# A change to a kernel

A Trainium2 kernel in raw Bass. Each change is traced through the code before it is run; then its result is given, and at the end why.

## The inputs

From the reference program:

~~~python
D_MODEL = 2048
BATCH = 1
SEQ = 256
DEPTH = 2
N_HEADS = 32
HEAD_DIM = 64
SWA_KV_HEADS = 4
SWA_WINDOW = 128
Q_BLOCK = 128
NSA_KV_HEADS = 4
CMP_LEN = 32
CMP_STRIDE = 16
CMP_HIDDEN = 512
SEL_LEN = 64
SEL_TOPK = 16
NSA_WINDOW = 512
D_FF = 5632
CONV_WIDTH = 3
RMS_EPS = 1e-6
MASK_VALUE = -1e30
FORCE_VALUE = 1e30
N_MIXERS = 2
N_SWA_LAYERS = (DEPTH + 1) // 2
N_NSA_LAYERS = DEPTH // 2
SWA_IN = N_HEADS * HEAD_DIM + 2 * SWA_KV_HEADS * HEAD_DIM
NSA_IN = N_HEADS * HEAD_DIM + 6 * NSA_KV_HEADS * HEAD_DIM + 3 * N_HEADS
F32 = jnp.float32
kernel_name = 'hybrid_swa_sink_nsa_convffn'
_drawn_inputs = setup_inputs
def setup_inputs(seed: int = 0) -> dict:
    key = jax.random.key(seed)
    ks = iter(jax.random.split(key, 32))
    def rnd(shape, scale):
        return jax.random.normal(next(ks), shape, jnp.float32) * scale
    HD = N_HEADS * HEAD_DIM
    return {
        'x': rnd((BATCH, SEQ, D_MODEL), 1.0),
        'norm_g': 1.0 + rnd((DEPTH, 4, D_MODEL), 0.02),
        'swa_w_in': rnd((N_SWA_LAYERS, D_MODEL, SWA_IN), D_MODEL ** -0.5),
        'swa_b_in': rnd((N_SWA_LAYERS, SWA_IN), 0.02),
        'swa_sinks': rnd((N_SWA_LAYERS, N_HEADS), 0.5),
        'swa_w_o': rnd((N_SWA_LAYERS, HD, D_MODEL), HD ** -0.5),
        'swa_b_o': rnd((N_SWA_LAYERS, D_MODEL), 0.02),
        'nsa_w_in': rnd((N_NSA_LAYERS, D_MODEL, NSA_IN), D_MODEL ** -0.5),
        'nsa_cmp_pe': rnd((N_NSA_LAYERS, 2, CMP_LEN, HEAD_DIM), 0.1),
        'nsa_cmp_w1': rnd((N_NSA_LAYERS, 2, CMP_LEN * HEAD_DIM, CMP_HIDDEN), (CMP_LEN * HEAD_DIM) ** -0.5),
        'nsa_cmp_b1': rnd((N_NSA_LAYERS, 2, CMP_HIDDEN), 0.02),
        'nsa_cmp_w2': rnd((N_NSA_LAYERS, 2, CMP_HIDDEN, HEAD_DIM), CMP_HIDDEN ** -0.5),
        'nsa_cmp_b2': rnd((N_NSA_LAYERS, 2, HEAD_DIM), 0.02),
        'nsa_w_o': rnd((N_NSA_LAYERS, HD, D_MODEL), HD ** -0.5),
        'ffn_w_gate': rnd((DEPTH, D_MODEL, D_FF), D_MODEL ** -0.5),
        'ffn_w_up': rnd((DEPTH, D_MODEL, D_FF), D_MODEL ** -0.5),
        'ffn_conv_w': rnd((DEPTH, CONV_WIDTH, D_FF), CONV_WIDTH ** -0.5),
        'ffn_conv_b': rnd((DEPTH, D_FF), 0.02),
        'ffn_w_down': rnd((DEPTH, D_FF, D_MODEL), D_FF ** -0.5),
    }
def setup_inputs(seed=0):
    import zlib
    import numpy as np
    out = dict(_drawn_inputs(seed))
    spreads = {}
    factors = {'nsa_cmp_b1': 6.862, 'nsa_cmp_b2': 4.131, 'ffn_conv_b': 3.557}
    for name, (base, spread) in spreads.items():
        noise = np.random.default_rng([zlib.crc32(name.encode()), seed]).standard_normal(out[name].shape)
        drawn = base * np.exp(spread * noise) if base else spread * noise
        out[name] = jnp.asarray(drawn.astype(out[name].dtype))
    for name, factor in factors.items():
        out[name] = (out[name] * factor).astype(out[name].dtype)
    return out
~~~

## The kernel

This version passes the check below. Parts that the changes do not touch are left out, as marked.

~~~python
from contextlib import ExitStack
import numpy as np
import concourse.bass as bass
from concourse import mybir
F32 = mybir.dt.float32
F32R = mybir.dt.float32r
ALU = mybir.AluOpType
ACT = mybir.ActivationFunctionType
P = 128
S = 256
D = 2048
F = 5632
# ... lines 13 to 16 left out
KT = D // P
FT = F // P
UNIT = 512
UT = UNIT // P
NF = F // UNIT
CK = 2
CW = CK * UNIT
RING = 4
CH = KT // CK
CHF = FT // CK
FC = CK * P
# ... lines 28 to 34 left out
TT = S // P
NP = 16
KV0, Q0, O0, FF0, DN0 = 0, 1, 5, 9, 31
KC1, KS1, KW1, WK1, WV1, Q1, O1, FF1, DN1 = 35, 36, 37, 38, 39, 40, 44, 48, 70
# ... lines 39 to 43 left out
TURNED_SUMS = 2
X_BANKS = 3
BLOCKS = 16
LAG = 2
FIRST_SLOT = 3
COMPRESSED, COMPRESSED_TURNED = -1, -2
LAST_SLOT = 47
# ... lines 51 to 57 stand in the diff
CHUNKS = first_chunk(UNITS)
MIXED_AT = first_chunk(KS1)
def used_up(u, c=CH - 1):
    return MIXED_AT + MIXED.index((u, c)) + 1
def freed_by(u, c=CH - 1):
    return MIXED.index((u, c)) + RING
def end_of(u):
    return first_chunk(u) + 14 if u in (O0, O1) else first_chunk(u + 1)
def halves_before(u):
    without = [b for base in (O0, DN0, O1, DN1) for b in range(base, base + 4)]
# ... lines 68 to 126 left out
def build_program(nc, x, gains, stream, b_in, b_o, sinks, conv, pe, b1, w2, b2k, b2v, w_gates, out):
    with ExitStack() as ctx:
        def sb(name, shape, dt=F32, c=ctx):
            return c.enter_context(nc.sbuf_tensor(name, [P] + shape if isinstance(shape, list) else shape, dt))
        def sem(name):
            return ctx.enter_context(nc.semaphore(name))
        sets = [ctx.enter_context(nc.psum_tensor(f"set{i}", [P, UT, 512], F32)) for i in range(2)]
# ... lines 134 to 136 left out
        norm_banks = [sets[0], sets[1], sets[0], sets[1], sets[1]]
# ... lines 138 to 140 left out
        x_sb = sb("x_sb", [CH, TT, FC])
# ... lines 142 to 162 left out
        r_token = sb("r_token", [TT])
# ... lines 164 to 172 left out
            hs = sb("hs", [KT, 2 * S], F32R, c)
        with ExitStack() as c:
            bo_rows = sb("bo_rows", [D], F32, c)
            gain_rows = sb("gain_rows", [D], F32, c)
# ... lines 177 to 186 left out
        with ExitStack() as c:
            out_f = sb("out_f", [KT, S], F32, c)
# ... lines 189 to 253 left out
        half_ready, evacuated = sem("half_ready"), sem("evacuated")
        const_in, late_in, filled = sem("const_in"), sem("late_in"), sem("filled")
        gains_in, rows_in, bo_in = sem("gains_in"), sem("rows_in"), sem("bo_in")
        x_in = [sem(f"x_in{c}") for c in range(CH)]
        post_in = sem("post_in")
        rows_turned = sem("rows_turned")
        q_scaled = sem("q_scaled")
# ... lines 261 to 266 stand in the diff
        r_spread, rnorm_ready = sem("r_spread"), sem("rnorm_ready")
        y_first, y_scaled = sem("y_first"), sem("y_scaled")
        y_part_sum, y_part_ready, y_root, y_inverse = sem("y_part_sum"), sem("y_part_ready"), sem("y_root"), sem("y_inverse")
        k_dup_ready, v_turned, v_ready = sem("k_dup_ready"), sem("v_turned"), sem("v_ready")
# ... lines 271 to 292 left out
        out_ready, out_done = sem("out_ready"), sem("out_done")
        diag_part = sem("diag_part")
        N_CONST = 9
        def items_before(layer, g=0):
# ... lines 297 to 345 left out
        def _(sp):
# ... lines 347 to 352 left out
            def x_chunk(c):
                sp.dma_start(xT[:, c * CK:(c + 1) * CK], x[:, c * CK:(c + 1) * CK]).then_inc(x_in[c], 16)
            x_chunk(0)
            for j in range(CK):
                sp.dma_start(raw[:, 0, j * UNIT:(j + 1) * UNIT],
                             stream[0][:, j * UNIT:(j + 1) * UNIT]).then_inc((raw_first, raw_in[0])[j], 16)
            for s in range(1, RING):
                x_chunk(s)
                sp.dma_start(raw[:, s, :], stream[s]).then_inc(raw_in[s], 16)
            for s in range(RING):
                x_chunk(RING + s)
            sp.dma_start(post_sb[:, 0:4], gains.rearrange("p (n two) k -> p n two k", two=2)[:, :, 1]).then_inc(post_in, 16)
            sp.dma_start(post_sb[:, 4], b_o).then_inc(post_in, 16)
            for s in range(RING):
                sp.wait_ge(lo_ready, s + 1)
                sp.dma_start(raw[:, s, :], stream[RING + s]).then_inc(raw_in[s], 16)
            for dst, src in consts:
                sp.dma_start(dst, src).then_inc(const_in, 16)
            turns = stream.rearrange("(n s) p c -> n s p c", s=RING)
            def fetch_run(lo, hi):
                with sp.Fori(0, (hi - lo) // RING) as n:
                    for s in range(RING):
                        sp.wait_ge(lo_ready, n * RING + (lo - RING + s + 1))
                        sp.dma_start(raw[:, s, :], turns[n + lo // RING, s]).then_inc(raw_in[s], 16)
            def fetch_outputs(o):
                for n, (k, c) in enumerate(PAIR_ORDER):
                    g = first_chunk(o) + n
                    sp.wait_ge(lo_ready, g - RING + 1)
                    sp.dma_start(raw[:, g % RING, :], stream[first_chunk(o + k) + c]).then_inc(raw_in[g % RING], 16)
            fetch_run(2 * RING, first_chunk(O0))
            fetch_outputs(O0)
            fetch_run(first_chunk(O0 + 2), MIXED_AT)
            for n, (u, c) in enumerate(MIXED):
                g = MIXED_AT + n
                sp.wait_ge(lo_ready, g - RING + 1)
                sp.dma_start(raw[:, g % RING, :], stream[first_chunk(u) + c]).then_inc(raw_in[g % RING], 16)
# ... lines 389 to 396 stand in the diff
        def _(pool):
            nc.gpsimd.memset(ones[:], 1.0).then_inc(filled, 1)
            nc.gpsimd.memset(eps[:], EPS).then_inc(filled, 1)
            nc.gpsimd.memset(ident[:], 0.0).then_inc(filled, 1)
# ... lines 401 to 404 left out
            nc.gpsimd.tensor_tensor(fold[:], ident[:, 0:HD], ident[:, HD:P], ALU.add).then_inc(filled, 1)
# ... lines 406 to 421 left out
            def bias_tables(layer):
# ... lines 423 to 430 left out
                if layer == 1:
# ... lines 432 to 434 left out
                    for i in range(HPG):
                        slope = float(np.exp2(np.float32(-8.0 * (i + 1) / NH)))
                        step(nc.gpsimd.tensor_scalar(bias_c[:, :, i, :], dist[:, 0:2 * NP].rearrange("p (t n) -> p t n", t=TT),
                                                     slope, 1.0, ALU.mult, ALU.mult))
# ... lines 439 to 453 left out
            def mask_values(g):
                if g > 0:
                    last_win = g * len(attention_pairs(1)) - 1
                    pool.wait_ge(o_ready, items_through(1, last_win))
                for part in range(2):
                    ins = nc.gpsimd.tensor_tensor(
                        vc_g[:, part].rearrange("p a b d -> p (a b) d"),
# ... lines 461 to 466 stand in the diff
                    nc.gpsimd.memset(blocks[0][:, :, :, GROUPS * NC:HD].bitcast(F32), 0.0).then_inc(pads_ready, 1)
                    nc.gpsimd.memset(blocks[1][:, :, :, GROUPS * NC:HD].bitcast(F32), 0.0).then_inc(pads_ready, 1)
                else:
                    pool.wait_ge(chunk_used, 2)
# ... lines 471 to 475 left out
                def normalize(m):
# ... lines 477 to 484 left out
                    for h, s in enumerate(pair_heads(layer, m)):
                        i, kind = attention_items(layer)[s]
                        if kind == "swa":
                            e = probs[:, b % 2, n, h, :]
                            nc.gpsimd.tensor_tensor(e[:, P:S], e[:, P:S], e[:, S:CAUSAL], ALU.add).then_inc(rows_merged, 1)
                            nc.gpsimd.tensor_scalar(e[:, 0:P], e[:, 0:P], recip[:, n, h, 0:1], 1.0, ALU.mult, ALU.mult)
                            pool.wait_ge(rows_merged, 2 * m + h + 1)
                            nc.gpsimd.tensor_scalar(e[:, P:S], e[:, P:S], recip[:, n, h, 1:2], 1.0, ALU.mult,
                                                    ALU.mult).then_inc(probs_ready, 1)
# ... lines 494 to 506 left out
                def next_bias(m):
# ... lines 508 to 510 left out
                    for h, s in enumerate(pair_heads(layer, m)):
# ... lines 512 to 517 left out
                        nc.gpsimd.tensor_scalar(t, t, 0.25, 1.0, ALU.mult, ALU.mult).then_inc(bias_ready, 1)
                for m in range(PAIRS[layer]):
                    normalize(m)
                    next_bias(m)
                    if layer == 0 and m > 0:
                        mask_turned(m - 1)
                    if layer == 1 and m > HPG and group_pair(layer, m)[1] == 2:
# ... lines 525 to 530 stand in the diff
                with pool.Fori(1, NF) as f:
# ... lines 532 to 537 stand in the diff
            def chunk(c, last_c, g, slot, u, rhs, width, kt0, at, tile_before=None, spread=0, low_ready=0):
                w = width
                for j in range(CK):
                    first, final = c == 0 and j == 0, c == last_c and j == CK - 1
                    r = rhs(kt0 + j)
                    def high(t):
                        cols = slice(j * UNIT + t * P, j * UNIT + (t + 1) * P)
                        return mm(sets[set_of(u)][:, t, 0:2 * w], whi[:, slot, cols], r, start=first, stop=final)
                    def low(t):
                        cols = slice(j * UNIT + t * P, j * UNIT + (t + 1) * P)
                        return mm(sets[set_of(u)][:, t, w:2 * w], wlo[:, slot, cols], r[:, 0:w], start=False, stop=False)
                    if first and low_ready:
                        pe.wait_ge(lo_ready, g + 1)
                        for t in range(UT):
                            if t >= CK and set_of(u) == 0:
                                pe.wait_ge(evacuated, UT * (u - 1) + CK * (t - 1))
                            elif at is not None:
                                pe.wait_ge(evacuated, at + t)
                            mm(sets[set_of(u)][:, t, 0:w], whi[:, slot, t * P:(t + 1) * P], r[:, 0:w], start=True, stop=False)
# ... lines 557 to 575 left out
                    for t in range(UT + 1):
                        if t < UT:
                            if tile_before and t % CK == 0:
                                tile_before(c * UT + j * CK + t // CK)
                            if c == 0 and j == 0 and at is not None:
                                pe.wait_ge(evacuated, at + t)
# ... lines 582 to 609 left out
            def token_chunk(u, k, source, c, g, tile_before=None):
# ... lines 611 to 615 left out
                for m, (j, t, i) in enumerate(turns):
# ... lines 617 to 620 left out
                    if kt == 0 and i == 0:
                        pe.wait_ge(evacuated, UT * (u if u == O1 else u - 1))
                    if m == 0:
                        pe.wait_ge(lo_ready, g + 1)
                    part = slice(S * (i == 2) + t * P, S * (i == 2) + (t + 1) * P)
                    w = wlo if i == 1 else whi
                    final = kt == CK * n - 1 and i == 2
                    ins = mm(sets[0][:, CK * (k % 2) + t, :], source[:, kt, part], w[:, g % RING, cols],
# ... lines 629 to 637 left out
            def output_pair(u, waits, before):
                for n, (k, c) in enumerate(PAIR_ORDER):
                    if (u, k, c) == (O1, 1, 0):
# ... lines 641 to 644 left out
            def turn_x(n, c):
                if n == 0:
                    pe.wait_ge(x_in[c], 16)
                    if c >= X_BANKS:
                        pe.wait_ge(x_copied, c - X_BANKS + 1)
# ... lines 650 to 657 stand in the diff
                    for t in range(TT):
                        if c == 0 and 1 <= n < 4:
                            if kt == 0 and t == 1:
                                ins.then_inc(x_half_turned, 1)
                                keep_busy(1)
# ... lines 663 to 669 stand in the diff
                        else:
                            o = norm_banks[n][:, c % UT if n == 4 else turn_bank(c, kt, t), kt * S + t * P:kt * S + (t + 1) * P]
                            src = x_sb[:, c, t, kt * P:(kt + 1) * P]
                        ins = nc.tensor.transpose(o, src, ident[:])
                ins.then_inc(x_turned, 1)
            def h_waits(n):
                def waits(c):
# ... lines 677 to 683 left out
                    elif c + 1 < CH:
# ... lines 685 to 707 left out
            def q_chunk(u, c, g, banks, tile_before=None):
                slot = g % RING
                for j in range(CK):
# ... lines 711 to 716 left out
                    for n, (t, i) in enumerate(turns):
                        if tile_before and n % 6 == 0:
                            tile_before(c * UT + j * CK + n // 6)
                        if kt == 0 and n == 0:
                            if u in (Q0 + 1, KW1):
                                pe.wait_ge(rnorm_ready, 1 if u < KW1 else 3)
                            if u in (Q0 + 2, Q0 + 3):
                                pe.wait_ge(evacuated, UT * (u - 1))
                            if u in (Q1, Q1 + 1):
                                pe.wait_ge(evacuated, UT * ((KW1 if u == Q1 else KS1) + 1))
                        if kt == 0 and n in (0, 6) and u in (Q1 + 2, Q1 + 3):
                            pe.wait_ge(evacuated, UT * (u - 1) + (2 if n == 0 else 4))
# ... lines 729 to 744 left out
            def attention(layer, host):
# ... lines 746 to 751 left out
                def scores(m, n):
# ... lines 753 to 760 left out
                    if kind == "cmp":
                        for p in range(HPG // 2):
                            pe.wait_ge(evacuated, UT * (q0 + g) + p + 1)
# ... lines 764 to 767 left out
                    if kind == "swa":
                        pe.wait_ge(evacuated, UT * (q0 + g) + i // 2 + 1)
# ... lines 770 to 868 left out
            def compress_chunk(u, c, g):
                n = u - WK1
                if c == 0:
                    pe.wait_ge(block_ready, n + 1)
                    pe.wait_ge(pads_ready, n + 1)
                    pe.wait_ge(evacuated, UT * (KC1 + 1))
# ... lines 875 to 889 left out
            def gate_products(c):
                o = sets[1][0:96, 1, :]
                if c == 0:
                    pe.wait_ge(wg_ready, 1)
                    pe.wait_ge(evacuated, UT * (KC1 + 1))
# ... lines 895 to 954 left out
            for layer in range(2):
# ... lines 956 to 990 left out
                def hid_waits(c):
                    if c % 2 == 0 and c // 2 >= NF - 2:
                        pe.wait_ge(hid_ready, NF * layer + c // 2 + 1)
                    elif c == 0:
# ... lines 995 to 997 left out
            def tail_tiles(c):
                for kt in range(CK):
                    for t in range(TT):
                        yield (t, slice(kt * P, (kt + 1) * P), sets[1][:, c, kt * S + t * P:kt * S + (t + 1) * P])
# ... lines 1002 to 1015 stand in the diff
        def _(act):
            A = nc.scalar.activation
            def split(g0, more=0, turn=0):
# ... lines 1019 to 1022 left out
                A(whi[:, slot, :], raw[:, slot, :], ACT.Copy).then_inc(hi_ready, 1)
            def loop_terms(lp):
                return (lp[0] * lp[1], lp[0] * (lp[1] // RING * 16), lp[0] * lp[2]) if lp else (0, 0, 0)
            def unit_first_half(u, lp=None, bias_of=None, scale=1.0, width=S, by_tile=False):
# ... lines 1027 to 1029 left out
                if bias_of is None:
                    if scale == 1.0 and not by_tile:
                        A(half[:, st, :, 0:width], sets[st][:, :, 0:width], ACT.Copy).then_inc(half_ready, UT)
                    else:
                        for t in range(UT):
                            A(half[:, st, t, :], sets[st][:, t, 0:S], ACT.Copy, scale=scale).then_inc(half_ready, 1)
                else:
                    for t in range(UT):
                        A(half[:, st, t, :], sets[st][:, t, 0:S], ACT.Identity, bias=bias_of(t),
                          scale=scale).then_inc(half_ready, 1)
            def unit(u, evac, lp=None, done=RING, after_split=None, norm_next=False):
                more, turn, _ = loop_terms(lp)
                n = CHF if (DN0 <= u < DN0 + 4 or u >= DN1) else CH
# ... lines 1043 to 1051 left out
            def load_sqrt():
                A(spare[:], eps[:], ACT.Sqrt)
            def take_root(k):
                act.wait_ge(total_sq, k + 1)
# ... lines 1056 to 1062 stand in the diff
                    if q > 0:
                        act.wait_ge(x_squared, 8 * n + 2 * (q - 1) + t + 1)
                    elif n > 0:
# ... lines 1066 to 1071 stand in the diff
                for kt in range(CK):
                    if c == 0 and kt == 0:
# ... lines 1074 to 1079 stand in the diff
                    ins = A(hs[:, c * CK + kt, 0:S], norm_banks[n][:, turn_bank(c, kt, 0), kt * S:(kt + 1) * S], ACT.Copy,
                            scale=g_sb[:, gain, c * CK + kt:c * CK + kt + 1])
                ins.then_inc(h_hi_ready, 1)
            def high_of_x(c):
                act.wait_ge(x_in[c], 16)
                for kt in range(CK):
                    k = c * CK + kt
                    ins = A(hs[:, k, 0:S], xT[:, k, :], ACT.Copy, scale=g_sb[:, 0, k:k + 1])
# ... lines 1088 to 1090 left out
            def bias_kv(which):
                act.wait_ge(summed, which + 1)
                t = (k_raw, v_raw)[which]
                for f in range(2):
                    b = 16 + 2 * which + f
                    A(t[:, 0, f, :], t[:, 0, f, :], ACT.Identity, bias=b_in_sb[:, b:b + 1]).then_inc(kv_biased, 1)
            def split_first():
                for j in range(CK):
                    act.wait_ge((raw_first, raw_in[0])[j], 16)
                    A(whi[:, 0, j * UNIT:(j + 1) * UNIT], raw[:, 0, j * UNIT:(j + 1) * UNIT],
                      ACT.Copy).then_inc((hi_first, hi_ready)[j], 1)
# ... lines 1102 to 1136 left out
            def y_evac(u, n, k):
                biased = O0 <= u < O0 + 4
                def evac():
                    for t in range(TT):
                        act.wait_ge(y_first if t == 0 else chunk_used, 4 * n + k + 1 if t == 0 else end_of(u))
                        src = sets[0][:, CK * (k % 2) + t, :]
                        if biased:
                            act.wait_ge(evacuated, UT * u + CK * (t + 1))
                            src = y[:, CK * k:CK * (k + 1), t, :]
                        if k > 0:
                            act.wait_ge(y_squared, 8 * n + 2 * (k - 1) + t + 1)
# ... lines 1148 to 1150 left out
                        A(dst, src, ACT.Square, accum_out=sq_y[:, t, k:k + 1]).then_inc(y_squared, 1)
                        if k == 3:
                            act.wait_ge(y_squared, 8 * n + 7 + t)
# ... lines 1154 to 1157 left out
            def attention(layer, host):
# ... lines 1159 to 1162 left out
                def copy_turned(m, h):
                    act.wait_ge(probs_turned, item(layer, m, h) + 1)
                    if pair_item(layer, m)[1] == "cmp":
# ... lines 1166 to 1168 left out
                        A(turned_c[:, 0, :], ps_turned[:, 0:S], ACT.Copy).then_inc(turned_copied, 1)
# ... lines 1170 to 1176 left out
                    A(turned[:, n, h, 0:wide], ps_turned[:, 0:wide], ACT.Copy).then_inc(turned_copied, 1)
                def copy_scores(m):
                    g = group_pair(layer, m)[0]
                    act.wait_ge(cmp_scored, g + 1)
                    A(scored_c[:], ps_scores[0][1][:, 0:S], ACT.Copy).then_inc(cmp_copied, 1)
                def exponents(m, h):
                    g, n = group_pair(layer, m)
                    i, kind = attention_items(layer)[attention_pairs(layer)[n][h]]
                    if kind == "cmp":
                        act.wait_ge(cmp_step, g * 6 + 3)
                        A(probs_c[:], probs_c[:], ACT.Exp, scale=-1.0).then_inc(exp_ready, 1)
# ... lines 1188 to 1199 left out
                def pair_high(m):
# ... lines 1201 to 1203 left out
                    A(os_[:, g * 4 + p, 0:S], ps_o[:, 0:S], ACT.Copy).then_inc(o_hi_ready, 1)
# ... lines 1205 to 1250 left out
            for layer in range(2):
# ... lines 1252 to 1263 left out
                def block_high(n):
                    act.wait_ge(block_built, n + 1)
                    A(blocks[n][:, :, 0, 0:GROUPS * NC], block_f[:], ACT.Copy).then_inc(block_hi, 1)
                def gate_weights_high():
                    act.wait_ge(late_in, 64)
                    A(wg_split[:, :, 0, :], wg_raw[:], ACT.Copy).then_inc(wg_hi, 1)
                def copy_z(n):
# ... lines 1271 to 1275 left out
                    A(z_sb[:], sets[1][:, 3 * n, :], ACT.Copy).then_inc(z_ready, 1)
                def copy_gates():
                    act.wait_ge(gate_dot, 1)
                    A(gate_t[0:96, :], sets[1][0:96, 1, 0:S], ACT.Copy).then_inc(gate_half, 1)
# ... lines 1280 to 1287 left out
                def copy_values():
                    for w in range(2):
                        act.wait_ge(v_turned, 2 + w)
                        A(v_nat[:, w].rearrange("p a b -> p (a b)"), sets[1][:, 1 - w, :], ACT.Copy).then_inc(v_ready, 1)
                def after_values():
                    if layer == 0:
                        act.wait_ge(v_turned, 1)
                        A(v_nat[:, 0].rearrange("p a b -> p (a b)"), sets[1][:, 0, :], ACT.Copy).then_inc(v_ready, 1)
# ... lines 1296 to 1308 left out
                    A(vc_all[0:GROUPS * NC, :], ps_o[0:GROUPS * NC, 0:HD], ACT.Copy).then_inc(vc_ready, 1)
                def q_bias(u):
                    if layer == 1:
                        return
                    for t in range(UT):
                        act.wait_ge(prepared, 2)
                        act.wait_ge(q_scaled, UT * (u - Q0) + t + 1)
                        A(qg[:, t, :], qg[:, t, :], ACT.Identity,
                          bias=b_q[:, UT * (u - Q0) + t:UT * (u - Q0) + t + 1]).then_inc(evacuated, 1)
                def copy_repeated():
                    act.wait_ge(vc_rep_done, 1)
                    A(vc_rep[:, 0, :], sets[1][:, 0, 0:GROUPS * HD], ACT.Copy).then_inc(vc_rep_hi, 1)
# ... lines 1321 to 1349 left out
                else:
                    unit(q0, lambda: q_bias(q0), after_split=after_split)
                    act.wait_ge(rows_turned, 1)
                    act.dma_start(rows.rearrange("n (k f) -> (n k) f", f=P), post_rows[0:5 * KT, :]).then_inc(rows_made, 16)
# ... lines 1354 to 1358 left out
                act.dma_start(gain_rows[:], rows[n].partition_broadcast(P)).then_inc(rows_in, 16)
# ... lines 1360 to 1366 left out
                def ffn_pair(ff, lp, f, first=False):
# ... lines 1368 to 1373 left out
                    A(gate[:], gate[:], ACT.Silu).then_inc(gate_ready, 1)
# ... lines 1375 to 1379 left out
                    A(hid[:, bass.ds(f * UT, UT), 0:S], gate[:], ACT.Copy).then_inc(hid_hi, 1)
                ffn_pair(ff, None, 0, True)
                with act.Fori(0, NF - 1) as f:
                    ffn_pair(ff + 2, (f, 2 * CH, 2 * UT), f + 1)
                act.wait_ge(chunk_used, first_chunk(dn))
                act.dma_start(gain_rows[:], rows[n + 1].partition_broadcast(P)).then_inc(rows_in, 16)
# ... lines 1386 to 1397 stand in the diff
            def split(g0, more=0):
                slot = g0 % RING
                dve.wait_ge(hi_ready, more + (g0 + 1))
                V.tensor_tensor(wlo[:, slot, :], raw[:, slot, :], whi[:, slot, :].bitcast(F32),
# ... lines 1402 to 1404 left out
            def unit(u, evac, lp=None, done=RING, after_split=None, norm_next=False):
                more, _ = loop_terms(lp)
                n = CHF if (DN0 <= u < DN0 + 4 or u >= DN1) else CH
# ... lines 1408 to 1416 left out
            def add_halves(u, dst, lp=None, scale=None, width=S):
                _, more_e = loop_terms(lp)
                st = set_of(u)
                for t in range(UT):
# ... lines 1421 to 1426 left out
                    ins.then_inc(evacuated, 1)
            def token_sum(squares, squared, value):
                dve.wait_ge(squared, value)
                V.tensor_reduce(sq_total[:], squares[:], mybir.AxisListType.X, ALU.add).then_inc(total_sq, 1)
            def token_inverse(k):
                dve.wait_ge(root_ready, k + 1)
                V.reciprocal(r_token[:], root[:]).then_inc(r_ready, 1)
# ... lines 1434 to 1437 left out
            def part_of_y(n):
                V.tensor_reduce(y_part[:], sq_y[:, :, 0:3], mybir.AxisListType.X, ALU.add).then_inc(y_part_sum, 1)
                dve.wait_ge(y_part_sum, n + 1)
                V.tensor_scalar(y_part[:], y_part[:], 1.0 / D, EPS, ALU.mult, ALU.add).then_inc(y_part_ready, 1)
            def inverse_of_y(n, t):
                dve.wait_ge(y_root, TT * n + t + 1)
                V.reciprocal(r_token[:, t:t + 1], root[:, t:t + 1]).then_inc(y_inverse, 1)
                dve.wait_ge(y_inverse, TT * n + t + 1)
# ... lines 1446 to 1475 left out
            def copy_x(c):
                dve.wait_ge(x_turned, c + 1)
                V.tensor_copy(x_sb[:, c].rearrange("p t f -> p (t f)"), norm_banks[0][:, c % X_BANKS, :]).then_inc(x_copied, 1)
# ... lines 1479 to 1503 left out
            def after_q0_split(c):
# ... lines 1505 to 1510 left out
                if c == RING + 3:
                    dve.wait_ge(const_in, 16 * N_CONST)
                    V.tensor_scalar(b_q[:], b_in_sb[:, 0:16], -HD ** -0.5, None, ALU.mult).then_inc(prepared, 1)
                    V.tensor_scalar(neg_sinks[:], sinks_sb[:], -1.0, None, ALU.mult).then_inc(prepared, 1)
# ... lines 1515 to 1522 left out
            def scale_y(u, n, k, t):
                cols = slice(k * UNIT, (k + 1) * UNIT)
                gain = gain_rows[:, cols].rearrange("p (a f) -> p a f", a=CK)
                part = y[:, CK * k:CK * (k + 1), t, :]
                dve.wait_ge(y_squared, 8 * n + 2 * k + t + 1)
                if O0 <= u < O0 + 4:
                    V.tensor_tensor(part, part, gain, ALU.mult).then_inc(y_scaled, 1)
                    return
                V.tensor_tensor(part, sets[0][:, CK * (k % 2) + t, :].rearrange("p (a f) -> p a f", a=CK), gain,
                                ALU.mult).then_inc(evacuated, CK)
            def y_evac(u, n, k):
                def evac():
                    if k == 0:
                        dve.wait_ge(rows_in, 16 * (n + 1))
                        if u == O0:
                            dve.wait_ge(bo_in, 16)
                    if O0 <= u < O0 + 4:
                        bias_row = bo_rows[:, k * UNIT:(k + 1) * UNIT].rearrange("p (a f) -> p a f", a=CK)
                        for t in range(TT):
                            dve.wait_ge(y_first if t == 0 else chunk_used, 4 * n + k + 1 if t == 0 else end_of(u))
                            V.tensor_tensor(y[:, CK * k:CK * (k + 1), t, :],
                                            sets[0][:, CK * (k % 2) + t, :].rearrange("p (a f) -> p a f", a=CK), bias_row,
                                            ALU.add).then_inc(evacuated, CK)
                    for t in range(TT if k < 3 else 1):
                        scale_y(u, n, k, t)
# ... lines 1548 to 1550 left out
            def add_y(lo, hi, done, by, f=slice(0, FC)):
                for t in range(TT):
                    ins = V.scalar_tensor_tensor(x_sb[:, lo:hi, t, f], y[:, lo:hi, t, f], r_token[:, t:t + 1],
                                                 x_sb[:, lo:hi, t, f], ALU.mult, ALU.add)
                ins.then_inc(done, by)
            def norms(n, u_last, gain, u=None):
                if n == 0:
# ... lines 1558 to 1569 stand in the diff
                        V.tensor_scalar(diag[:, t, :], ident[:], r_token[:, t:t + 1], None, ALU.mult).then_inc(diag_part, 1)
# ... lines 1571 to 1580 stand in the diff
                    inverse_of_y(n, t)
# ... lines 1582 to 1598 stand in the diff
                low_of_h(n + 1, gain, 5)
                split(g0 + 7)
                token_sum(sq_x, x_squared, 8 * (n + 2))
                low_of_h(n + 1, gain, 6)
                token_inverse(n + 1)
                make_diag()
                low_of_h(n + 1, gain, 7)
            def spread_to_rnorm(n):
                dve.wait_ge(r_spread, n + 1)
                if n == 0:
                    V.tensor_copy(post_rows[0:5 * KT, :], norm_banks[0][0:5 * KT, UT - 1, S:S + P]).then_inc(rows_turned, 1)
                V.tensor_copy(rnorm[:], norm_banks[n][:, UT - 1, 0:S]).then_inc(rnorm_ready, 1)
                dve.wait_ge(rnorm_ready, n + 1)
            def times_r(u, t, k):
                dve.wait_ge(evacuated, UT * (u + 1))
                V.tensor_tensor(t, t, row_of_r(t.shape[1]), ALU.mult).then_inc(summed, 1)
                dve.wait_ge(summed, k)
            def attention(layer, host):
# ... lines 1617 to 1620 left out
                def add_bias(m, h):
# ... lines 1622 to 1626 left out
                    if kind == "cmp":
# ... lines 1628 to 1630 left out
                        V.tensor_tensor(flat, ps_scores[0][0][:, 0:TT * HPG * NP], bias_c[:].rearrange("p a b n -> p (a b n)"),
                                        ALU.add).then_inc(scores_read, 1)
# ... lines 1633 to 1649 left out
                def reciprocals(m):
# ... lines 1651 to 1653 left out
                    if kind == "cmp":
                        V.tensor_reduce(sum_c[:], probs_c[:], mybir.AxisListType.X, ALU.add).then_inc(cmp_step, 1)
# ... lines 1656 to 1661 left out
                        V.tensor_tensor(sum_c[:], sum_c[:], gates_c, ALU.mult).then_inc(cmp_step, 1)
                        dve.wait_ge(cmp_step, g * 6 + 6)
                        V.tensor_tensor(probs_c[:], probs_c[:], sum_c[:].unsqueeze(3).to_broadcast([P, TT, HPG, NP]),
                                        ALU.mult).then_inc(cmp_probs, 1)
# ... lines 1666 to 1672 left out
                    if kind == "swa":
                        V.tensor_tensor(total[:, b], sums[:, b], sink_e[:, b], ALU.add).then_inc(total_ready, 2)
# ... lines 1675 to 1897 left out
def kernel(**a):
# ... lines 1899 to 1908 left out
    parts = []
    for layer in range(2):
# ... lines 1911 to 1945 left out
~~~

## The check

Each version is built for the chip and then run in the instruction-level simulator with its race detector on. The run must end, and the outputs must be finite and agree with the reference within bounds. A version can fail by a data race, a semaphore race, a deadlock, NaN or inf, wrong values, a read of memory that it has not written, or a refusal by the build. The simulator fills memory that was never written with NaN and refuses most reads of bytes that still belong to an earlier tile.

## Change 1, to the kernel above

~~~diff
--- before.py
+++ after.py
@@ -51,7 +51,8 @@
 PAIR_ORDER = [(0, c) for c in range(5)] + [(1, 0), (0, 5)] + [(1, c) for c in range(1, 6)] + [(0, 6), (0, 7), (1, 6), (1, 7)]
 IDLE_PRODUCTS = (4, 3)
 FIRST_PRODUCTS = 10
-OUT_PARTS = [(0, 4, 2), (4, 8, 4), (8, 12, 6), (12, 14, 7), (14, 15, 8), (15, 16, 9)]
+TAIL_ADDED = ((2, 3, 5, 6, 7), (4,))
+OUT_PARTS = [(0, 4, 2, 0), (4, 8, 4, 0), (8, 12, 6, 0), (12, 14, 7, 0), (14, 15, 7, 1), (15, 16, 7, 2)]
 def first_chunk(u):
     longer = min(max(u - DN0, 0), 4) + min(max(u - DN1, 0), 4)
     return CH * u + (CHF - CH) * longer
@@ -261,6 +262,7 @@
         rows_made, x_copied, kv_biased = sem("rows_made"), sem("x_copied"), sem("kv_biased")
         prepared = sem("prepared")
         x_half, x_half_turned, h_hi_half, h_half = sem("x_half"), sem("x_half_turned"), sem("h_hi_half"), sem("h_half")
+        x_more, y_last, y_times_r, out_more = sem("x_more"), sem("y_last"), sem("y_times_r"), sem("out_more")
         x_ready, x_turned, h_hi_ready, h_ready = sem("x_ready"), sem("x_turned"), sem("h_hi_ready"), sem("h_ready")
         x_squared, y_squared, total_sq = sem("x_squared"), sem("y_squared"), sem("total_sq")
         root_ready, r_ready, diag_ready = sem("root_ready"), sem("r_ready"), sem("diag_ready")
@@ -389,8 +391,10 @@
             fetch_run(MIXED_AT + len(MIXED), first_chunk(O1))
             fetch_outputs(O1)
             fetch_run(first_chunk(O1 + 2), CHUNKS)
-            for lo, hi, copies in OUT_PARTS:
-                sp.wait_ge(out_ready, copies)
+            for lo, hi, by_scalar, by_vector in OUT_PARTS:
+                sp.wait_ge(out_ready, by_scalar)
+                if by_vector:
+                    sp.wait_ge(out_more, by_vector)
                 sp.dma_start(out[:, lo:hi], out_f[:, lo:hi]).then_inc(out_done, 16)
             sp.wait_ge(out_done, 16 * len(OUT_PARTS))
         @block.gpsimd
@@ -461,6 +465,30 @@
                         vc_rep[:, part, g * HD:(g + 1) * HD].bitcast(F32).unsqueeze(1).to_broadcast([P, HPG, HD]),
                         own_head[:].unsqueeze(2).to_broadcast([P, HPG, HD]), ALU.mult)
                 ins.then_inc(v_staged, 1)
+            def scale_last_y(n):
+                gain = gain_rows[:, 3 * UNIT:4 * UNIT].rearrange("p (a f) -> p a f", a=CK)
+                part = y[:, 3 * CK:4 * CK, 1, :]
+                pool.wait_ge(rows_in, 16 * (n + 1))
+                pool.wait_ge(y_squared, 8 * n + 8)
+                pool.wait_ge(evacuated, UT * ((O0, DN0, O1, DN1)[n] + 4))
+                nc.gpsimd.tensor_tensor(part, part, gain, ALU.mult).then_inc(y_last, 1)
+                pool.wait_ge(y_last, n + 1)
+            def add_residual(n, parts):
+                if n == 0:
+                    pool.wait_ge(y_scaled, 7)
+                else:
+                    pool.wait_ge(evacuated, UT * ((DN0, O1, DN1)[n - 1] + 3) + CK)
+                for k, c in enumerate(parts):
+                    if n < 3 and c == 2:
+                        scale_last_y(n)
+                    for t in range(TT):
+                        pool.wait_ge(y_inverse, TT * n + t + 1)
+                        nc.gpsimd.tensor_scalar(y[:, c, t, :], y[:, c, t, :], r_token[:, t:t + 1], 1.0, ALU.mult,
+                                                ALU.mult).then_inc(y_times_r, 1)
+                    pool.wait_ge(y_times_r, TT * ((CH - 1) * n + k + 1))
+                    nc.gpsimd.tensor_tensor(x_sb[:, c], x_sb[:, c], y[:, c], ALU.add).then_inc(x_more, 1)
+                if n == 3:
+                    scale_last_y(n)
             for layer in range(2):
                 if layer == 1:
                     pool.wait_ge(chunk_used, first_chunk(KC1))
@@ -525,6 +553,7 @@
                         mask_values(group_pair(layer, m)[0])
                 if layer == 0:
                     mask_turned(PAIRS[0] - 1)
+                add_residual(2 * layer, range(1, CH))
                 ff = FF0 if layer == 0 else FF1
                 pool.wait_ge(chunk_used, first_chunk(ff))
                 nc.gpsimd.tensor_copy(cw[:].rearrange("p a b -> p (a b)"), conv_sb[:, layer, 0, :]).then_inc(cw_ready, 1)
@@ -532,6 +561,7 @@
                     pool.wait_ge(conv_step, f * 3 + layer * 3 * NF)
                     nc.gpsimd.tensor_copy(cw[:].rearrange("p a b -> p (a b)"),
                                           conv_sb[:, layer, f, :]).then_inc(cw_ready, 1)
+                add_residual(2 * layer + 1, range(1, CH) if layer == 0 else TAIL_ADDED[1])
         @block.tensor
         def _(pe):
             mm = nc.tensor.matmul
@@ -650,8 +680,12 @@
                 elif n < 4 and c == 0:
                     keep_busy(0)
                     pe.wait_ge(x_half, TT * (n - 1) + 1)
+                elif n < 4:
+                    pe.wait_ge(x_more, (CH - 1) * (n - 1) + c)
+                elif c in TAIL_ADDED[0]:
+                    pe.wait_ge(x_ready, n + TAIL_ADDED[0].index(c))
                 else:
-                    pe.wait_ge(x_ready, CH * (n - 1) + c + 1 - (TURNED_SUMS if n == 4 else 0))
+                    pe.wait_ge(x_more, (CH - 1) * (n - 1) + TAIL_ADDED[1].index(c) + 1)
                 if n == 4 and c >= UT:
                     pe.wait_ge(out_ready, c - UT + 1)
                 for kt in range(CK):
@@ -663,7 +697,7 @@
                                 pe.wait_ge(x_half, TT * n)
                             if kt == 1 and t == 0:
                                 ins.then_inc(x_half_turned, 1)
-                                pe.wait_ge(x_ready, CH * (n - 1) + 1)
+                                pe.wait_ge(x_ready, n)
                         if n == 0:
                             o = norm_banks[n][:, c % X_BANKS, t * S + kt * P:t * S + (kt + 1) * P]
                             src = xT[:, c * CK + kt, t * P:(t + 1) * P]
@@ -1002,14 +1036,13 @@
             for c in range(TURNED_SUMS):
                 for n, (t, f, o) in enumerate(tail_tiles(c)):
                     mm(o, x_sb[:, c, t, f], ident[:], start=n == 0, stop=False)
-            for half_of in range(TT):
-                pe.wait_ge(diag_part, half_of + 1)
-                for c in range(TURNED_SUMS):
+            for c in range(TURNED_SUMS):
+                for half_of in range(TT):
+                    pe.wait_ge(diag_part, half_of + 1)
                     for n, (t, f, o) in enumerate(tail_tiles(c)):
                         if t == half_of:
                             ins = mm(o, y[:, c, t, f], diag[:, t, :], start=False, stop=n == CK * TT - 1)
-                    if half_of == TT - 1:
-                        ins.then_inc(x_turned, 1)
+                ins.then_inc(x_turned, 1)
             for c in range(TURNED_SUMS, CH):
                 turn_x(4, c)
         @block.scalar
@@ -1056,7 +1089,8 @@
                 A(root[:], sq_total[:], ACT.Sqrt, bias=eps[:], scale=1.0 / D).then_inc(root_ready, 1)
             def square_x(n, q):
                 if n > 0:
-                    act.wait_ge(x_ready, CH * (n - 1) + CK * (q + 1))
+                    act.wait_ge(x_ready, n)
+                    act.wait_ge(x_more, (CH - 1) * (n - 1) + CK * q + 1)
                 else:
                     act.wait_ge(x_copied, CK * (q + 1))
                 for t in range(TT):
@@ -1066,6 +1100,10 @@
                         act.wait_ge(y_squared, 8 * n - 1 + t)
                     A(unread[:, t, :].rearrange("p (a f) -> p a f", a=CK), x_sb[:, q * CK:(q + 1) * CK, t, :], ACT.Square,
                       accum_out=sq_x[:, t, q:q + 1]).then_inc(x_squared, 1)
+            def copy_last_y(n):
+                act.wait_ge(evacuated, UT * ((DN0, O1, DN1)[n - 1] + 3) + CK)
+                A(y[:, 3 * CK:4 * CK, 1, :], sets[0][:, CK + 1, :].rearrange("p (a f) -> p a f", a=CK),
+                  ACT.Copy).then_inc(evacuated, CK)
             def high_of_h(n, gain, c):
                 if c > 0:
                     act.wait_ge(x_turned, CH * n + c + 1)
@@ -1074,6 +1112,8 @@
                         for t, src in enumerate(turned_half(n)):
                             act.wait_ge(x_half_turned, TT * (n - 1) + t + 1)
                             ins = A(hs[:, 0, t * P:(t + 1) * P], src, ACT.Copy, scale=g_sb[:, gain, 0:1])
+                            if t == 0 and n > 1:
+                                copy_last_y(n - 1)
                         ins.then_inc(h_hi_half, 1)
                         act.wait_ge(x_turned, CH * n + 1)
                         continue
@@ -1386,12 +1426,11 @@
                 load_sqrt()
                 for k in range(4):
                     unit(dn + k, y_evac(dn + k, n + 1, k), norm_next=k == 3)
-            for c in range(CH):
+            copy_last_y(3)
+            for c in range(CH - 1):
                 act.wait_ge(x_turned, CH * 4 + c + 1)
-                for part in [slice(0, CK)] if c < CH - 1 else [slice(0, 1), slice(1, 2)]:
-                    A(out_f[:, c * CK + part.start:c * CK + part.stop, :],
-                      norm_banks[4][:, c % UT, part.start * S:part.stop * S].rearrange("p (a s) -> p a s", s=S),
-                      ACT.Copy).then_inc(out_ready, 1)
+                A(out_f[:, c * CK:(c + 1) * CK, :], norm_banks[4][:, c % UT, :].rearrange("p (a s) -> p a s", s=S),
+                  ACT.Copy).then_inc(out_ready, 1)
         @block.vector
         def _(dve):
             V = nc.vector
@@ -1558,12 +1597,6 @@
                     dve.wait_ge(y_scaled, 7)
                 else:
                     dve.wait_ge(evacuated, UT * u_last + CK)
-                def last_y():
-                    scale_y(u_last, n, 3, 1)
-                    if n == 0:
-                        dve.wait_ge(y_scaled, 8)
-                    else:
-                        dve.wait_ge(evacuated, UT * (u_last + 1))
                 if u is None:
                     for t in range(TT):
                         inverse_of_y(n, t)
@@ -1571,10 +1604,20 @@
                         ins = V.scalar_tensor_tensor(x_sb[:, 2, t, :], y[:, 2, t, :], r_token[:, t:t + 1], x_sb[:, 2, t, :],
                                                      ALU.mult, ALU.add)
                     ins.then_inc(x_ready, 1)
-                    for c in range(3, CH):
+                    for c in (3, 5):
                         add_y(c, c + 1, x_ready, 1)
-                        if c == 4:
-                            last_y()
+                    for t in range(TT):
+                        if t == 1:
+                            dve.wait_ge(y_last, n + 1)
+                        for c in (6, 7):
+                            ins = V.scalar_tensor_tensor(x_sb[:, c, t, :], y[:, c, t, :], r_token[:, t:t + 1], x_sb[:, c, t, :],
+                                                         ALU.mult, ALU.add)
+                            if t == 1:
+                                ins.then_inc(x_ready, 1)
+                    dve.wait_ge(x_turned, CH * 5)
+                    for kt in range(CK):
+                        V.tensor_copy(out_f[:, KT - CK + kt, :],
+                                      norm_banks[4][:, (CH - 1) % UT, kt * S:(kt + 1) * S]).then_inc(out_more, 1)
                     return
                 g0 = first_chunk(u)
                 for t in range(TT):
@@ -1582,17 +1625,12 @@
                     V.scalar_tensor_tensor(x_sb[:, 0, t, 0:P], y[:, 0, t, 0:P], r_token[:, t:t + 1], x_sb[:, 0, t, 0:P],
                                            ALU.mult, ALU.add).then_inc(x_half, 1)
                 add_y(0, 1, x_ready, 1, slice(P, FC))
-                last_y()
                 low_of_h(n + 1, gain, 0)
-                add_y(1, 2, x_ready, 1)
-                add_y(2, 4, x_ready, 2)
                 low_of_h(n + 1, gain, 1)
                 split(g0 + 3)
                 low_of_h(n + 1, gain, 2)
-                add_y(4, 6, x_ready, 2)
                 split(g0 + 4)
                 low_of_h(n + 1, gain, 3)
-                add_y(6, 8, x_ready, 2)
                 split(g0 + 5)
                 low_of_h(n + 1, gain, 4)
                 split(g0 + 6)
~~~

### Trace

1. The hunks, in order.
 - Constants: `TAIL_ADDED`; `OUT_PARTS` gains a fourth field.
 - Semaphores: `x_more`, `y_last`, `y_times_r`, `out_more`.
 - SP: output DMAs wait on `out_ready` and sometimes `out_more`.
 - Pool: `scale_last_y` and `add_residual`, over `y`, `x_sb`, `r_token`, `gain_rows`; called twice per layer.
 - PE: `turn_x` waits move to `x_more` and the new `x_ready` counts; the diag products of the tail run chunk by chunk.
 - ACT: `square_x` waits; new `copy_last_y` from `sets[0]` bank 3 to `y[:, 6:8, 1]`; last loop stops at chunk 6.
 - DVE: `last_y` and most `add_y` calls go; the tail adds 2, 3, 5, 6, 7 and copies out chunk 7.

2. `x_ready` counts. DVE gives one per norm for n=0,1,2, so 3. The tail gives 4 (c=2), 5 and 6 (c=3, 5), then 7 and 8 at t=1 of c=6 and 7. PE waits `n + TAIL_ADDED[0].index(c)`: 4, 5, 6, 7, 8 for c=2, 3, 5, 6, 7. `turn_x(n, 0)` waits `x_ready, n`, met by `norms(n-1)`. All match.

3. `x_more` counts. `add_residual` gives 7 for each of n=0,1,2, then 1. For n=2, c=5 PE waits 7+5=12, the fifth add of the second call. The tail c=4 waits 21+0+1=22, the last add. `square_x(n, q)` reads chunks 2q and 2q+1 and waits `7(n-1) + 2q + 1`; q=3, n=1 gives 7. These cover the reads.

4. `y_times_r`: two per chunk. At n=3, k=0 the wait is 2*(21+1)=44, against 42+2. For n=1, k=0 it is 16 = 14+2. The Pool read of scaled `y` follows a wait on the producer, which the Trainium skill wants even between Pool instructions if cores differ; here partitions match as well.

5. Who finishes the last quarter of `y` at n=0? DVE adds the bias for both t, so `evacuated` reaches 4*9=36. `scale_y` for t=0 of k=3 makes `y_scaled` 7. Pool waits 7, then in `scale_last_y(0)` 16 on `rows_in`, 8 on `y_squared` and 36 on `evacuated`. Chunks 6 and 7 are touched only after `y_last` 1, since scaling stands before c=2. The product is taken once and is complete.

6. n=1 and n=2: DVE brings `evacuated` to UT*(u+3)+CK for u=DN0 or O1. `high_of_h(2, ..)` calls `copy_last_y(1)`, which indexes `(DN0, O1, DN1)[0]`, DN0; n=3 gives O1. It reads bank CK+1=3, where k=3, t=1 stands, and adds 2, so 140 for DN0. Pool waits UT*(31+4)=140. The n=3 copy follows the DN1 units: 4*74=296. Matches.

7. Can this cycle? The ACT copy waits on `x_half_turned` 3, from PE, which waits on `x_half`, from DVE, which needs `y_inverse` only. Pool waits for the ACT copy before chunk 2. PE waits for Pool at c=1 and later, but c=0 needs only DVE. DVE `low_of_h` follows PE. In the tail ACT makes the copy before it waits for any `x_turned`; `y_last` needs the copy and Pool, which waits for `y_inverse`, made by DVE before its own wait for `y_last`. No cycle.

8. Could two `evacuated` increments swap? The ACT increment waits on the DVE increment before it. The next unit needs `hs`, and `h_hi_half` is on an ACT instruction after the copy; ScalarE is strict FIFO by the Trainium skill's TensorE page. Later increments depend on products made from `hs`. The order holds.

9. `r_token` is now read by Pool. Does `token_inverse` overwrite it early? It needs all x squares; q=3 waits for the seventh `x_more`, after all Pool reads. `inverse_of_y` for t=1 writes another column than the one Pool reads for t=0. Closed.

10. `gain_rows`: the next DMA into it in the FFN waits `chunk_used, first_chunk(dn)`, and PE gets there only after `x_more` for c=7, after `scale_last_y`. For the layer 1 load, ACT has itself waited for `x_more` 14 in `square_x(2, 3)`. Ordered.

11. Does `out_f` share bytes with `gain_rows`? They are in sibling `ExitStack` blocks. With a common base, `bo_rows` takes 0 to 8 KiB, `gain_rows` 8 to 16 KiB, and the last quarter is 14 to 16 KiB, which is chunk 7 of `out_f` (2 KiB per chunk). Chunk 7 needs `x_ready` 8, hence `y_last`. The lines between the blocks are left out, so the base is not certain. Only chunk 5 has lost an order against that read; chunks 0 to 4 had none before either.

12. PSUM at n=2: `norm_banks[2]` is `sets[0]`, and `copy_last_y(1)` reads its bank 3. Before, turning c=1 came after `last_y`; now `x_more` 8 can come before the ACT copy. Does `turn_bank(1, ..)` give 3? The function is left out. `spread_to_rnorm` reads `norm_banks[n][:, UT - 1, 0:S]`, so bank 3 serves the spread, and n=0 turns through `X_BANKS = 3` banks, 0 to 2. The c=0 turns could precede `last_y` before, so they avoid bank 3. Printed lines show no write of bank 3 for c=1. From c=2 on, `x_more` 9 follows `scale_last_y`, which waits for the copy. For n=1, 3 and 4 the turns are in `sets[1]`.

13. Next unit into bank 3 of `sets[0]`: the printed early path waits `UT*(u-1)+CK*(t-1)`, +4 at t=3, after the copy.

14. Reuse of `y`: Pool reads of norm n end before `x_more` for c=7, which PE needs before the products that lead to the next writes of `y`. At the tail Pool scales only c=4 in place, DVE reads 2, 3, 5, 6, 7, and PE reads c=0, 1. Disjoint. `x_sb` chunks are split the same way.

15. Tail products. In `tail_tiles` n=0, 2 are t=0 and n=1, 3 are t=1. Per chunk, x products start with `start=n == 0`, then diag products accumulate and n=3 stops. Chunks 0 and 1 use banks 0 and 1, so ACT reading bank 0 while PE writes bank 1 is no collision. `x_turned` still rises once per chunk.

16. Output. `out_ready` reaches 7; PE at c=7 waits 4, the copy of chunk 3 out of bank 3. DVE waits `x_turned` 40 and reads bank 3 while ACT may read bank 2. SP waits 2, 4, 6, 7, then `out_more` 1, 2. `out_done` is 16*6.

17. Legality: Pool touches only SBUF, with a `[P, 1]` pointer and the same `tensor_scalar` form as elsewhere. The ACT copy is PSUM to SBUF, `[P, 2, 256]` on both sides. No new buffers are added.

18. Every count and handover that can be formed closes. The riskiest new access is the ACT read of `sets[0]` bank 3 in `copy_last_y(1)` beside the turn of chunk 1; the best closing evidence is the reservation of bank `UT - 1` for the spread, with `scale_last_y` before c=2. A data race there is the main alternative. The forecast is a pass.

Verdict before the run: it passes the check (chance of passing: 77 in 100).

### Result

The version passed the check. It also gave the right result on a Trainium2 chip.

## Why change 1 passed

A near version failed with a data race:

~~~text
RaceCondition: Single-core race (core 0)
READ(gain_rows) without proper synchronization with prior op WRITE(hs) which is Activation instruction #288, but this READ is only synchronized with Activation instructions through #275.
Prior Instruction I-10397 : ACT Activation out=[dt.float32r@hs_set+3584:[[8192, 128], [1, 256]]] in=[dt.float32@set1_set+768:[[2048, 128], [1, 256]], 0, dt.float32@g_sb_set+39:[[128, 128], [1, 1]], 0] func=ActivationFunctionType.Copy  update:S[h_hi_ready]++1
[cut]
~~~

From that version to this one:

~~~diff
--- before.py
+++ after.py
@@ -480,5 +480,5 @@
                     pool.wait_ge(evacuated, UT * ((DN0, O1, DN1)[n - 1] + 3) + CK)
                 for k, c in enumerate(parts):
-                    if c == 3 * CK:
+                    if n < 3 and c == 2:
                         scale_last_y(n)
                     for t in range(TT):
~~~

`hs` and `gain_rows` stand in separate `with ExitStack() as c:` blocks, so their bytes can be shared. The easiest break is Pool's read of `gain_rows[:, 3 * UNIT:4 * UNIT]` in `scale_last_y` while ACT already writes the next `hs`.

The message names that pair. `hs_set+3584` is 7 * 512 elements, so ACT writes `hs[:, 7, 0:S]`, bytes 14336 to 15360 of the row. That is chunk 3 with kt 1, read from `sets[1]` bank 1, and gain row 2 (39 = 2 * 16 + 7). If `bo_rows` starts where `hs` does, the last quarter of `gain_rows` is bytes 14336 to 16384, which agrees with the report.

ACT writes that chunk after `x_turned`, and PE turns chunk 3 after `pe.wait_ge(x_more, (CH - 1) * (n - 1) + c)`, which is 3 for n=1. In the near version `if c == 3 * CK:` scaled only before chunk 6, after five `x_more` increments, so nothing ordered the read before the write. With `if n < 3 and c == 2:` the read, closed by `pool.wait_ge(y_last, n + 1)`, precedes `x_more` 2, hence chunk 3. The deciding rule is the checker's: a read and a write of overlapping bytes on two different engines need a semaphore order. It comes from the message and the code.

The trace in hindsight. The forecast was right, but the trace never tested the deciding pair. Step 10 checked `gain_rows` only against its next DMA and step 11 only against `out_f`; neither asked about `hs`. Step 12 did use the right line, `scale_last_y` before c=2, for a PSUM bank. Step 14 is false: "Pool scales only c=4 in place" and "Disjoint". `add_residual` at n=3 also calls `scale_last_y(3)`, which rewrites `y[:, 6:8, 1]`; DVE's reads are ordered by `dve.wait_ge(y_last, n + 1)`. Steps 11 and 12 rested on left-out lines, the base and `turn_bank`; the pass reports no race at either. The message's offset agrees with the common base for `hs`.

To carry over. When a last read of a buffer moves to another engine or later in its chain, list every tensor from sibling allocation scopes that can share its bytes, and check that the count released to the next writer comes after that read.
